# Two-layer encoder with windowed attention, spatial gating and convolved feed-forward

A Trainium2 kernel in Tile, and a series of changes to it. Each change is traced through the code, then its result is given.

Each layer projects a normed input into attention and a spatial gating unit, adds both through `w_o` to the residual `xr`, then runs an up projection, a convolved gate and a down projection. Projection weights arrive by DMA in `rawp`; ScalarE rounds them into `hip`, VectorE leaves the remainder in `lop`, and TensorE sums three float32r products in PSUM. Activations live in `slots`, and steps queued in `waiting` are traced inside later matmul blocks by `let_in`. The feed-forward runs in two `HALVES`: `up_in` fills `ys` and `mixes`, and `down_blocks` lists plain blocks and sevenfold blocks, which do two row blocks by two column blocks with seven products instead of eight. Semaphores and slots follow from tracked accesses, and all SBUF pools share a partition of 224 KiB, the size that the Trainium skill states on the page "SBUF — State Buffer".

## The inputs

The reference program's inputs, by name, type and shape:

~~~text
x: float32 [1, 256, 2048]
norm1_g: float32 [2, 2048]
w_in: float32 [2, 2048, 3584]
q_norm_g: float32 [2, 128]
k_norm_g: float32 [2, 128]
sink: float32 [2, 8]
sgu_ln_g: float32 [2, 1024]
sgu_ln_b: float32 [2, 1024]
w_s: float32 [2, 8, 128, 128]
b_s: float32 [2, 8, 128]
attn_out_g: float32 [2, 1024]
sgu_out_g: float32 [2, 1024]
w_o: float32 [2, 2048, 2048]
norm2_g: float32 [2, 2048]
w_up: float32 [2, 2048, 11264]
conv_w: float32 [2, 3, 11264]
conv_b: float32 [2, 11264]
w_down: float32 [2, 5632, 2048]
~~~

## The kernel

This version passes the check below.

~~~python
from contextlib import ExitStack
import concourse.bass as bass
import concourse.tile as tile
from concourse import mybir
from concourse.masks import make_identity
from concourse._compat import with_exitstack
F32 = mybir.dt.float32
F32R = mybir.dt.float32r
U16 = mybir.dt.uint16
AF = mybir.ActivationFunctionType
ALU = mybir.AluOpType
AX = mybir.AxisListType
P = 128
D = 2048
SEQ = 256
DEPTH = 2
DFF = 5632
HD = 128
NQ = 8
EPS = 1e-6
MASKED = -1e30
LOWEST = -3e38
NK = D // P
NF = DFF // P
W = 512
KB = 4
UW = 256
UB = 8
AHEAD = 100000
WARM = 10
HALVES = ((0, 20), (20, NF))
FAST = ((4, 8, 14), (4, 8, 14, 18))
def sevens(half, pair):
    return FAST[half] if half == 0 or pair == 0 else ()
def down_blocks(half, pair):
    f0, f1 = HALVES[half]
    c = (2 * pair, 2 * pair + 1)
    fast = sevens(half, pair)
    if not fast:
        return [((n,), tuple(range(k, min(k + KB, f1))), False) for n in c for k in range(f0, f1, KB)]
    plain = [k for k in range(f0, f1) if k - f0 - (k - f0) % 2 not in fast]
    out = []
    for i in range(0, len(plain), KB):
        ks = tuple(plain[i : i + KB])
        own = [((c[0],), ks, False), ((c[1],), ks, False)]
        if i // KB < len(fast):
            k = f0 + fast[i // KB]
            own.insert(1 if i + KB < len(plain) else 0, (c, (k, k + 1), True))
        out += own
    return out
C_N1, C_AG, C_SG, C_N2, C_CW = 0, 16, 24, 32, 48
N_COL = 48 + 4 * 2 * NF
R_QG, R_KG, R_SINK, R_LG, R_LB, R_BS = 0, 128, 256, 264, 264 + 1024, 264 + 2048
@with_exitstack
def encoder(ctx: ExitStack, tc: tile.TileContext, xT, x, w_in, w_gu, w_o, w_up, w_down, wsT, pcol, prow, rope, out):
    nc = tc.nc
    pool = lambda name, bufs, **kw: ctx.enter_context(tc.tile_pool(name=name, bufs=bufs, **kw))
    const = pool("const", 1)
    lay = pool("lay", 2)
    slots = pool("slots", 48)
    evp = pool("evp", 4)
    rawp = pool("rawp", 4)
    hip = pool("hip", 3)
    lop = pool("lop", 3)
    scr = pool("scr", 4)
    small = pool("small", 2)
    mmp = pool("mmp", 3, space=bass.MemoryType.PSUM)
    tpp = pool("tpp", 2, space=bass.MemoryType.PSUM)
    def sl(shape, dt=F32):
        return slots.tile(shape, dt, tag="sl", name="sl")
    def row():
        return sl([P, W])
    def ev():
        return evp.tile([P, 2, SEQ], F32, tag="ev", name="ev")
    def sc(shape):
        return scr.tile(shape, F32, tag="sc", name="sc")
    def st(shape, tag):
        return small.tile(shape, F32, tag=tag, name=tag)
    def mm():
        return mmp.tile([P, 2, W], F32, tag="mm", name="mm")
    def tp(shape):
        return tpp.tile(shape, F32, tag="tp", name="tp")
    xr = const.tile([P, 2, D], F32, tag="xr", name="xr")
    def urgent():
        return tc.high_priority(offset=AHEAD)
    def load_first(dst, src):
        tc.keep_in_program_order(nc.sync.dma_start(dst, src))
    with urgent():
        pc = lay.tile([P, N_COL], F32, tag="pc", name="pc")
        nc.scalar.dma_start(pc[:, :C_CW], pcol[0, :, :C_CW])
    ones = const.tile([P, P], F32, tag="ones", name="ones")
    with urgent():
        nc.vector.memset(ones, 1.0)
        warm = tp([P, P])
        for _ in range(WARM):
            nc.tensor.matmul(warm, ones, ones, start=True, stop=True)
        xs = [sl([P, 2, SEQ]) for _ in range(2)]
        first_raws = [rawp.tile([P, 4 * W], F32, tag="raw", name="raw") for _ in range(2)]
        for k in range(KB):
            load_first(xs[k // 2][:, k % 2, :], xT[:, k, :])
            load_first(first_raws[0][:, k * W : (k + 1) * W], w_in[0, 2, :, k * W : (k + 1) * W])
        for k in range(KB):
            load_first(first_raws[1][:, k * W : (k + 1) * W], w_in[0, 0, :, k * W : (k + 1) * W])
    mhalf = const.tile([P, 8], F32, tag="mhalf", name="mhalf")
    nc.scalar.activation(mhalf, ones[:, :8], AF.Copy, scale=-0.5)
    def hi_tile():
        return hip.tile([P, 4 * W], F32R, tag="hi", name="hi")
    def raw_tile():
        return rawp.tile([P, 4 * W], F32, tag="raw", name="raw")
    def lo_tile():
        return lop.tile([P, 4 * W], F32R, tag="lo", name="lo")
    def lo_part(lo, part, hi):
        nc.vector.tensor_tensor(out=lo, in0=part, in1=hi.bitcast(F32), op=ALU.subtract)
    def split_weights(src, loaded=None, step=4 * W):
        n = src.shape[-1]
        with urgent():
            raw = loaded
            if raw is None:
                raw = raw_tile()
                nc.sync.dma_start(raw[:, :n], src)
            hi, lo = hi_tile(), lo_tile()
            for a in range(0, n, step):
                cs = slice(a, min(a + step, n))
                nc.scalar.activation(hi[:, cs], raw[:, cs], AF.Copy)
                lo_part(lo[:, cs], raw[:, cs], hi[:, cs])
        return hi, lo
    def latest(engine=mybir.EngineType.PE):
        return next(i for i in reversed(nc.cur_bb.bb.instructions) if i.engine == engine)
    waiting = []
    def after(n, step):
        waiting.append(step if n == 0 else lambda: after(n - 1, step))
    def let_in():
        for step in waiting[:]:
            waiting.remove(step)
            with tc.issue_after(latest()), urgent():
                step()
    def rows_by_cols(ps, acts, src, first, last, raw=None, apart=False):
        hi, lo = split_weights(src, raw, 4 * W if raw is None else W)
        def product(m, kk, part):
            w = (hi if part < 2 else lo)[:, kk * W : (kk + 1) * W]
            nc.tensor.matmul(
                ps[m], acts[kk][:, part % 2, m * P : (m + 1) * P], w,
                start=first and kk == 0 and part == 0, stop=last and kk == KB - 1 and part == 2,
            )
        if apart:
            for m in range(2):
                for kk in range(KB):
                    for part in range(3):
                        product(m, kk, part)
            return
        for kk in range(KB):
            for m in range(2):
                product(m, kk, 0)
                product(m, kk, 1)
            for m in range(2):
                product(m, kk, 2)
            if kk == 1:
                let_in()
    def direct(ps, acts, src, fresh, done, apart=False):
        hi, lo = split_weights(src)
        def product(m, kk, part):
            w = (hi if part < 2 else lo)[:, kk * W : (kk + 1) * W]
            first = m not in fresh
            fresh.add(m)
            nc.tensor.matmul(
                ps[m], acts[kk][:, part % 2, m * P : (m + 1) * P], w,
                start=first, stop=done and kk == len(acts) - 1 and part == 2,
            )
        if apart:
            for m in range(2):
                for kk in range(len(acts)):
                    for part in range(3):
                        product(m, kk, part)
            return
        for kk in range(len(acts)):
            for m in range(2):
                product(m, kk, 0)
                product(m, kk, 1)
            for m in range(2):
                product(m, kk, 2)
            if kk == 1:
                let_in()
    def mixed(y):
        t = y.rearrange("p a (m t) -> p (a m) t", t=P)
        e = ev().rearrange("p a (m t) -> p (a m) t", t=P)
        a21 = t[:, 1:2, :].to_broadcast([P, 2, P])
        nc.vector.tensor_tensor(out=e[:, 0:2, :], in0=a21, in1=t[:, 0:4:3, :], op=ALU.subtract)
        nc.vector.tensor_tensor(out=e[:, 2, :], in0=t[:, 0, :], in1=e[:, 1, :], op=ALU.subtract)
        nc.vector.tensor_tensor(out=e[:, 3, :], in0=t[:, 2, :], in1=e[:, 2, :], op=ALU.subtract)
        return parts(e.rearrange("p a t -> p (a t)"), [P, W])
    def seven(left, right, more, acts, mix, src, used_left, used_right, first, last):
        with urgent():
            raw = raw_tile()
            nc.sync.dma_start(raw, src)
            sums = raw_tile()
            hi, lo, his, los = hi_tile(), lo_tile(), hi_tile(), lo_tile()
            nc.scalar.activation(hi[:, : 3 * W], raw[:, : 3 * W], AF.Copy)
            b = raw.rearrange("p (g c) -> p g c", c=W)
            s = sums.rearrange("p (g c) -> p g c", c=W)
            b12 = b[:, 3:4, :].to_broadcast([P, 2, W])
            nc.vector.tensor_tensor(out=s[:, 0:2, :], in0=b12, in1=b[:, 0:3:2, :], op=ALU.add)
            nc.vector.tensor_tensor(out=s[:, 2, :], in0=s[:, 0, :], in1=b[:, 2, :], op=ALU.add)
            nc.vector.tensor_tensor(out=s[:, 3, :], in0=s[:, 2, :], in1=b[:, 1, :], op=ALU.add)
            nc.scalar.activation(his, sums, AF.Copy)
            lo_part(lo[:, : 3 * W], raw[:, : 3 * W], hi[:, : 3 * W])
            lo_part(los, sums, his)
        def own(kk, m):
            return [acts[kk][:, j, m * P : (m + 1) * P] for j in range(2)]
        def mix_of(j):
            return [t[:, j * P : (j + 1) * P] for t in mix]
        used_more = set() if first else set(range(4))
        for ps, used, m, a, w, g in (
            (left, used_left, 0, own(1, 0), (hi, lo), 1),
            (right, used_right, 0, mix_of(3), (hi, lo), 2),
            (more, used_more, 0, own(0, 0), (hi, lo), 0),
            (more, used_more, 1, mix_of(2), (his, los), 2),
            (more, used_more, 2, mix_of(1), (his, los), 0),
            (more, used_more, 3, mix_of(0), (his, los), 1),
            (left, used_left, 1, own(1, 1), (his, los), 3),
        ):
            cs = slice(g * W, (g + 1) * W)
            new = m not in used
            used.add(m)
            nc.tensor.matmul(ps[m], a[0], w[0][:, cs], start=new, stop=False)
            nc.tensor.matmul(ps[m], a[1], w[0][:, cs], start=False, stop=False)
            nc.tensor.matmul(ps[m], a[0], w[1][:, cs], start=False, stop=ps is more and last)
    def seven_out(more, c):
        t, v, r = ev(), ev(), ev()
        t, v, r = [a.rearrange("p a b -> p (a b)") for a in (t, v, r)]
        l, h = slice(c * W, (c + 1) * W), slice((c + 1) * W, (c + 2) * W)
        with urgent():
            nc.scalar.copy(t, more[0])
            nc.vector.tensor_tensor(out=v, in0=t, in1=more[1], op=ALU.subtract)
            nc.vector.tensor_tensor(out=r, in0=more[2], in1=v, op=ALU.subtract)
            nc.vector.tensor_tensor(out=xr[:, 1, l], in0=xr[:, 1, l], in1=more[3], op=ALU.subtract)
            nc.vector.tensor_tensor(out=xr[:, 1, h], in0=xr[:, 1, h], in1=more[3], op=ALU.add)
        nc.vector.tensor_tensor(out=xr[:, 0, l], in0=xr[:, 0, l], in1=t, op=ALU.add)
        nc.vector.tensor_tensor(out=xr[:, 1, l], in0=xr[:, 1, l], in1=v, op=ALU.add)
        nc.vector.tensor_tensor(
            out=xr[:, :, h], in0=xr[:, :, h], in1=r.unsqueeze(1).to_broadcast([P, 2, W]), op=ALU.add
        )
    def take(steps):
        for step in steps:
            with tc.issue_after(latest()):
                step()
    def unit(acts, w, steps=()):
        ps = mm()
        his, los = [], []
        for b in range(0, NK, UB):
            h, lo = split_weights(w[:, b * UW : (b + UB) * UW])
            his.append(h)
            los.append(lo)
        def tile_of(tiles, k, i):
            c = k % UB * UW + i * P
            return tiles[k // UB][:, c : c + P]
        for k in range(NK):
            for i in range(2):
                x1 = acts[k].rearrange("p a b -> p (a b)")
                nc.tensor.matmul(ps[:, i, :], tile_of(his, k, i), x1, start=k == 0, stop=False)
            if k == 5:
                let_in()
        for i in range(2):
            for k in range(NK):
                nc.tensor.matmul(
                    ps[:, i, :SEQ], tile_of(los, k, i), acts[k][:, 0, :], start=False, stop=k == NK - 1
                )
                if i == 0 and k == 1:
                    take(steps)
        return ps
    def joined(ps):
        with urgent():
            rest = ev()
            nc.scalar.copy(rest, ps[:, :, SEQ:])
            s = ev()
            nc.vector.tensor_tensor(out=s, in0=ps[:, :, :SEQ], in1=rest, op=ALU.add)
        return s
    def split_act(src, g):
        t = sl([P, 2, SEQ], F32R)
        nc.scalar.activation(t[:, 0, :], src, AF.Copy, scale=g)
        nc.vector.scalar_tensor_tensor(
            out=t[:, 1, :], in0=src, scalar=g, in1=t[:, 0, :].bitcast(F32), op0=ALU.mult, op1=ALU.subtract
        )
        return t
    def split_plain(src):
        t = sl([P, 2, SEQ], F32R)
        nc.scalar.activation(t[:, 0, :], src, AF.Copy)
        nc.vector.tensor_tensor(out=t[:, 1, :], in0=src, in1=t[:, 0, :].bitcast(F32), op=ALU.subtract)
        return t
    def parts(src, shape):
        hi, lo = sl(shape, F32R), sl(shape, F32R)
        nc.scalar.activation(hi, src, AF.Copy)
        nc.vector.tensor_tensor(out=lo, in0=src, in1=hi.bitcast(F32), op=ALU.subtract)
        return hi, lo
    def matmul3(out, a, b, start=True, stop=True):
        nc.tensor.matmul(out, a[0], b[0], start=start, stop=False)
        nc.tensor.matmul(out, a[0], b[1], start=False, stop=False)
        nc.tensor.matmul(out, a[1], b[0], start=False, stop=stop)
    def add_squares(acc, src, first):
        if first:
            nc.scalar.activation(acc, src, AF.Square)
        else:
            junk = sc([P, 2, SEQ])
            nc.scalar.activation(junk, src, AF.Square)
            nc.vector.tensor_tensor(out=acc, in0=acc, in1=junk, op=ALU.add)
    def inv_rms(sums, n, tag, width, r=None):
        v = st([P, width], tag + "v")
        nc.vector.tensor_scalar(v, sums, 1.0 / n, EPS, op0=ALU.mult, op1=ALU.add)
        r = st([P, width], tag + "r") if r is None else r
        nc.gpsimd.tensor_tensor(out=r, in0=v, in1=mhalf[:, :width], op=ALU.pow)
        return r
    def inv_rms_cols(acc, n, tag):
        nc.vector.tensor_tensor(out=acc[:, 0, :], in0=acc[:, 0, :], in1=acc[:, 1, :], op=ALU.add)
        got = st([P, 2], tag + "r")
        def turned():
            t = tp([P, 2, P])
            for m in range(2):
                nc.tensor.transpose(t[:, m, :], acc[:, 0, m * P : (m + 1) * P], ident)
            v = st([P, 2], tag + "s")
            nc.vector.tensor_reduce(out=v, in_=t, axis=AX.X, op=ALU.add)
            inv_rms(v, n, tag, 2, got)
        waiting.append(turned)
        return got
    def sum_squares(ssq, c, by_vector=False):
        for m in range(2):
            junk = sc([P, W])
            rows = xr[:, m, c * W : (c + 1) * W]
            if by_vector:
                nc.vector.tensor_tensor_reduce(
                    out=junk, in0=rows, in1=rows, scale=1.0, scalar=0.0,
                    op0=ALU.mult, op1=ALU.add, accum_out=ssq[:, m, c : c + 1],
                )
            else:
                nc.scalar.activation(junk, rows, AF.Square, accum_out=ssq[:, m, c : c + 1])
    def inv_rms_rows(ssq, tag):
        v = st([P, 2], tag + "s")
        nc.vector.tensor_reduce(out=v, in_=ssq, axis=AX.X, op=ALU.add)
        return inv_rms(v, D, tag, 2)
    def as_rows(r):
        rb = lay.tile([P, SEQ], F32, tag="rb", name="rb")
        def turned():
            t = tp([P, SEQ])
            for m in range(2):
                nc.tensor.transpose(t[:, m * P : (m + 1) * P], r[:, m : m + 1].to_broadcast([P, P]), ident)
            nc.scalar.copy(rb, t)
        waiting.append(turned)
        return rb
    def layer_params(l, eng):
        pc = lay.tile([P, N_COL], F32, tag="pc", name="pc")
        eng.dma_start(pc[:, :C_CW], pcol[l, :, :C_CW])
        return pc
    def layer_params_rest(l, pc, eng):
        qk = lay.tile([P, 264], F32, tag="qk", name="qk")
        eng.dma_start(qk, prow[l : l + 1, 0:264].partition_broadcast(P))
        eng.dma_start(pc[:, C_CW:], pcol[l, :, C_CW:])
        return qk
    def rope_tables(qk, ropes):
        tabs = []
        for g0 in (R_QG, R_KG):
            t = sl([P, 2, 2, HD])
            for m in range(2):
                nc.vector.tensor_tensor(out=t[:, 0, m, :], in0=ropes[:, 0, m, :], in1=qk[:, g0 : g0 + HD], op=ALU.mult)
                for a, b in ((0, 64), (64, 0)):
                    nc.vector.tensor_tensor(
                        out=t[:, 1, m, a : a + 64],
                        in0=ropes[:, 1, m, a : a + 64],
                        in1=qk[:, g0 + b : g0 + b + 64],
                        op=ALU.mult,
                    )
            tabs.append(t)
        nsink = lay.tile([P, NQ], F32, tag="nsink", name="nsink")
        nc.vector.tensor_scalar_mul(nsink, qk[:, R_SINK : R_SINK + NQ], -1.0)
        return tabs, nsink
    def gating_tables(l):
        ws = [sl([P, 4, P]) for _ in range(2)]
        for i in range(2):
            nc.sync.dma_start(ws[i], wsT[l, :, 4 * i : 4 * i + 4, :])
        rows = []
        for r0 in (R_LG, R_LB, R_BS):
            for i in range(2):
                t = sl([P, W])
                nc.sync.dma_start(t, prow[l : l + 1, r0 + i * W : r0 + (i + 1) * W].partition_broadcast(P))
                rows.append(t)
        return ws, rows
    def apart(srcs):
        halves = []
        for src in srcs:
            h = sl([P, 2, 2 * P], U16)
            nc.scalar.copy(h, src.bitcast(U16).rearrange("p (n b) -> p b n", b=2))
            halves.append(h)
        return halves
    def sent(halves):
        tall = sl([P, 4, SEQ], U16)
        for m in range(2):
            nc.sync.dma_start_transpose(tall[:, :, m * P : (m + 1) * P], halves[m].rearrange("p b n -> p (b n)"))
        return tall
    def together(tall):
        t = sl([P, 2, SEQ])
        words = t.rearrange("p a b -> p (a b)").bitcast(U16).rearrange("p (n b) -> p b n", b=2)
        nc.scalar.copy(words, tall.rearrange("p (b a) n -> p b (a n)", b=2))
        return t
    def rotate(rows, m, nh, tab):
        v = rows.rearrange("p (h d) -> p h d", d=HD)
        a = sl([P, nh, HD])
        nc.vector.tensor_tensor(
            out=a, in0=v, in1=tab[:, 0, m, :].unsqueeze(1).to_broadcast([P, nh, HD]), op=ALU.mult
        )
        b = sl([P, nh, HD])
        for lo, hi in ((0, 64), (64, 0)):
            nc.vector.tensor_tensor(
                out=b[:, :, lo : lo + 64],
                in0=v[:, :, hi : hi + 64],
                in1=tab[:, 1, m, lo : lo + 64].unsqueeze(1).to_broadcast([P, nh, 64]),
                op=ALU.mult,
            )
        nc.vector.tensor_tensor(out=a, in0=a, in1=b, op=ALU.add)
        return a
    def head_squares(rows, nh, ms):
        sq = sc([P, nh * HD])
        nc.scalar.activation(sq, rows, AF.Square)
        nc.vector.tensor_reduce(out=ms, in_=sq.rearrange("p (h d) -> p h d", d=HD), axis=AX.X, op=ALU.add)
    def gained(tiles, g0, pc):
        return [split_act(t[:, i, :], pc[:, g0 + 2 * j + i : g0 + 2 * j + i + 1]) for j, t in enumerate(tiles) for i in range(2)]
    def attend(g, ps, r, kT, v, tab, qk, nsink, acc, pc, outs):
        ms = st([P, 2, 4], "qms")
        rot = []
        for m in range(2):
            q = row()
            with urgent():
                nc.scalar.activation(q, ps[:, m, :], AF.Copy, scale=r[:, m : m + 1])
            head_squares(q, 4, ms[:, m, :])
            rot.append(rotate(q, m, 4, tab))
        qr = inv_rms(ms.rearrange("p a b -> p (a b)"), HD, "q", 8)
        qs = st([P, 8], "qs")
        nc.vector.tensor_scalar_mul(qs, qr, HD**-0.5)
        rows = [rot[m].rearrange("p h d -> p (h d)") for m in range(2)]
        halves = [apart([rows[m][:, h : h + 2 * HD] for m in range(2)]) for h in (0, 2 * HD)]
        yield
        talls = [sent(h) for h in halves]
        yield
        qT = []
        for tall in talls:
            pq = parts(together(tall), [P, 2, SEQ])
            qT += [[v[:, i, :] for v in pq] for i in range(2)]
        yield
        scores = []
        for pr in range(2):
            nmx = st([P, 2, 2], "nmx")
            for i in range(2):
                h = 2 * pr + i
                t = tp([P, 2, SEQ])
                s = sl([P, 2, SEQ])
                for m in range(2):
                    matmul3(t[:, m, :], [v[:, m * P : (m + 1) * P] for v in qT[h]], [v[:, g, :] for v in kT])
                for m in range(2):
                    nc.vector.tensor_tensor_reduce(
                        out=s[:, m, :],
                        in0=t[:, m, :],
                        in1=mask[:, m, :],
                        scale=qs[:, 4 * m + h : 4 * m + h + 1],
                        scalar=LOWEST,
                        op0=ALU.add,
                        op1=ALU.max,
                        accum_out=nmx[:, i, m : m + 1],
                    )
                scores.append(s)
            h0 = 4 * g + 2 * pr
            sink = qk[:, R_SINK + h0 : R_SINK + h0 + 2].unsqueeze(2).to_broadcast([P, 2, 2])
            nsk = nsink[:, h0 : h0 + 2].unsqueeze(2).to_broadcast([P, 2, 2])
            nm = st([P, 2, 2], "nm")
            nc.vector.scalar_tensor_tensor(out=nm, in0=nmx, scalar=-1.0, in1=nsk, op0=ALU.mult, op1=ALU.min)
            es = st([P, 2, 2], "es")
            nc.vector.tensor_tensor(out=es, in0=nm, in1=sink, op=ALU.add)
            rs = st([P, 2, 2], "rs")
            for i in range(2):
                s = scores[2 * pr + i]
                for m in range(2):
                    nc.scalar.activation(s[:, m, :], s[:, m, :], AF.Exp, bias=nm[:, i, m : m + 1], accum_out=rs[:, i, m : m + 1])
            nc.scalar.activation(es, es, AF.Exp)
            nc.vector.tensor_tensor(out=rs, in0=rs, in1=es, op=ALU.add)
            rec = st([P, 2, 2], "rec")
            nc.vector.reciprocal(rec, rs)
            for i in range(2):
                s = scores[2 * pr + i]
                for m in range(2):
                    nc.vector.tensor_scalar_mul(s[:, m, :], s[:, m, :], rec[:, i, m : m + 1])
            yield
        for pr in range(2):
            pT = []
            for b in range(2):
                t = tp([P, 2, SEQ])
                for i in range(2):
                    for m in range(2):
                        nc.tensor.transpose(
                            t[:, i, m * P : (m + 1) * P], scores[2 * pr + i][:, m, b * P : (b + 1) * P], ident
                        )
                pT.append(parts(t.rearrange("p a b -> p (a b)"), [P, W]))
            yield
            t = tp([P, W])
            for b in range(2):
                matmul3(t, [w[:, g * HD : (g + 1) * HD] for w in v[b]], pT[b], b == 0, b == 1)
            o = sl([P, 2, SEQ])
            nc.scalar.copy(o.rearrange("p a b -> p (a b)"), t)
            add_squares(acc, o, g == 0 and pr == 0)
            outs.extend(gained([o], C_AG + 4 * g + 2 * pr, pc))
            yield
    qk = None
    ident = const.tile([P, P], F32, tag="ident", name="ident")
    make_identity(nc, ident)
    mask = const.tile([P, 2, SEQ], F32, tag="mask", name="mask")
    nc.gpsimd.memset(mask, 0.0)
    nc.gpsimd.affine_select(
        out=mask[:, 0, P:], in_=mask[:, 0, P:], compare_op=ALU.is_ge, fill=MASKED,
        base=0, pattern=[[-1, P]], channel_multiplier=1,
    )
    nc.gpsimd.affine_select(
        out=mask[:, 1, :P], in_=mask[:, 1, :P], compare_op=ALU.is_ge, fill=MASKED,
        base=0, pattern=[[1, P]], channel_multiplier=-1,
    )
    params = (pc, qk)
    hT = []
    def next_rows(c, gain, pcs, far=False):
        halves = [sl([P, 2, 2, SEQ], U16) for _ in range(2)]
        with urgent():
            for m in range(2):
                words = xr[:, m, c * W : (c + 1) * W].bitcast(U16)
                nc.scalar.copy(halves[m], words.rearrange("p (j n b) -> p j b n", j=2, b=2))
        tall = [sl([P, 4, SEQ], U16) for _ in range(2)]
        def asked():
            for j in range(2):
                for m in range(2):
                    half = halves[m][:, j, :, :].rearrange("p b n -> p (b n)")
                    nc.sync.dma_start_transpose(tall[j][:, :, m * P : (m + 1) * P], half)
            waiting.append(joined_halves if far else lambda: waiting.append(joined_halves))
        def joined_halves():
            for j in range(2):
                t = sl([P, 2, SEQ])
                words = t.rearrange("p a b -> p (a b)").bitcast(U16).rearrange("p (n b) -> p b n", b=2)
                nc.scalar.copy(words, tall[j].rearrange("p (b a) n -> p b (a n)", b=2))
                for i in range(2):
                    g = gain + 2 * (2 * c + j) + i
                    hT.append(split_act(t[:, i, :], pcs[:, g : g + 1]))
        waiting.append(asked)
    def first_rows(b):
        with urgent():
            for j in (2 * b, 2 * b + 1):
                if b:
                    t = sl([P, 2, SEQ])
                    nc.sync.dma_start(t, xT[:, 2 * j : 2 * j + 2, :])
                else:
                    t = xs[j]
                for i in range(2):
                    c = C_N1 + 2 * j + i
                    hT.append(split_act(t[:, i, :], pc[:, c : c + 1]))
    def residual(ps, c, r=None):
        with urgent():
            for m in range(2):
                to = xr[:, m, c * W : (c + 1) * W]
                if r is None:
                    nc.vector.tensor_tensor(out=to, in0=ps[m], in1=to, op=ALU.add)
                else:
                    nc.vector.scalar_tensor_tensor(
                        out=to, in0=ps[m], scalar=r[:, m : m + 1], in1=to, op0=ALU.mult, op1=ALU.add
                    )
    ssq = st([P, 2, 4], "ssq")
    NB = NK // KB
    for l in range(DEPTH):
        pc, qk = params
        acts = hT
        def in_rows(ps, c, b):
            src = w_in[l, c, :, b * KB * W : (b + 1) * KB * W]
            raw = first_raws.pop(0) if l == 0 and first_raws else None
            rows_by_cols(ps, acts[b * KB : b * KB + KB], src, b == 0, b == NB - 1, raw)
        psk, psq = mm(), mm()
        for b in range(NB):
            if l == 0:
                first_rows(b)
                with tc.issue_after(latest(mybir.EngineType.Activation)):
                    if b == 1:
                        ropes = const.tile([P, 2, 2, HD], F32, tag="ropes", name="ropes")
                        nc.scalar.dma_start(ropes, rope)
                        qk = layer_params_rest(0, pc, nc.scalar)
            if b == NB - 1:
                if l == 0:
                    with tc.issue_after(latest(mybir.EngineType.SP)), urgent():
                        for m in range(2):
                            nc.sync.dma_start(xr[:, m, :], x[:, m, :])
                    for c in range(4):
                        sum_squares(ssq, c)
                tabs, nsink = rope_tables(qk, ropes)
                r1 = inv_rms_rows(ssq, "x")
            in_rows([psk[:, m, :] for m in range(2)], 2, b)
            if l == 0:
                in_rows([psq[:, m, :] for m in range(2)], 0, b)
            elif b == NB - 2:
                in_rows([psq[:, m, :] for m in range(2)], 0, 0)
        if l:
            for b in range(1, NB):
                in_rows([psq[:, m, :] for m in range(2)], 0, b)
        acca = sl([P, 2, SEQ])
        atts = []
        kms = st([P, 2, 2], "kms")
        kv = []
        for m in range(2):
            t = sl([P, W])
            with urgent():
                nc.scalar.activation(t, psk[:, m, :], AF.Copy, scale=r1[:, m : m + 1])
            head_squares(t[:, : 2 * HD], 2, kms[:, m, :])
            kv.append(t)
        rk = inv_rms(kms.rearrange("p a b -> p (a b)"), HD, "k", 4)
        krot = []
        for m in range(2):
            a = rotate(kv[m][:, : 2 * HD], m, 2, tabs[1])
            nc.vector.tensor_tensor(
                out=a, in0=a, in1=rk[:, 2 * m : 2 * m + 2].unsqueeze(2).to_broadcast([P, 2, HD]), op=ALU.mult
            )
            krot.append(a)
        vs = [parts(kv[m][:, 2 * HD :], [P, 2 * HD]) for m in range(2)]
        kT = []
        khalves = apart([a.rearrange("p h d -> p (h d)") for a in krot])
        ktall = []
        def sent_keys():
            ktall.append(sent(khalves))
        def turned_keys():
            kT.extend(parts(together(ktall[0]), [P, 2, SEQ]))
        def chunk(c, steps):
            t = mm()
            ps = [t[:, m, :] for m in range(2)]
            for b in range(NB):
                in_rows(ps, c, b)
                take(steps[b])
            return t
        def group_steps(g, ps):
            it = attend(g, ps, r1, kT, vs, tabs[0], qk, nsink, acca, pc, atts)
            return lambda: next(it)
        first = group_steps(0, psq)
        first()
        ps = chunk(1, [[sent_keys], [turned_keys, first], [], [first]] if l else [[], [], [sent_keys, first], [turned_keys]])
        r1b = as_rows(r1)
        second = group_steps(1, ps)
        second()
        ws, lrows = gating_tables(l)
        vn = []
        stats = st([P, 2, 2, 6], "bns")
        for i in range(2):
            if l:
                between = [[[first], [first], [], [first]], [[first, second], [first], [second, first], [second]]]
            else:
                between = [[[first], [first], [first], [second]], [[second], [], [first], [first]]]
            ps = chunk(3 + i, between[i])
            for m in range(2):
                t = row()
                with urgent():
                    nc.scalar.activation(t, ps[:, m, :], AF.Copy, scale=r1[:, m : m + 1])
                nc.scalar.activation(t, t, AF.Gelu_apprx_tanh)
                nc.vector.bn_stats(out=stats[:, m, i, :], in_=t)
                vn.append(t)
        mv = st([P, 2, 2], "mv")
        for m in range(2):
            nc.vector.bn_aggr(out=mv[:, m, :], in_=stats[:, m, :, :])
        var = st([P, 2], "lnv")
        nc.vector.tensor_scalar_add(var, mv[:, :, 1], EPS)
        rstd = st([P, 2], "lnr")
        nc.gpsimd.tensor_tensor(out=rstd, in0=var, in1=mhalf[:, :2], op=ALU.pow)
        r1b2 = r1b.unsqueeze(1).to_broadcast([P, 2, SEQ])
        sg, fs = [], []
        def gated(u, mid, end):
            s = joined(unit(acts, w_gu[l, u], mid))
            take(end)
            with urgent():
                nc.vector.tensor_tensor(out=s, in0=s, in1=r1b2, op=ALU.mult)
                t = sl([P, 2, SEQ])
                nc.scalar.activation(t, s, AF.Gelu_apprx_tanh)
            sg.append(t)
        def spatial(u):
            i, a = u // 2, 2 * (u % 2)
            f = tp([P, 2, SEQ])
            for h in range(2):
                for m in range(2):
                    nc.tensor.matmul(
                        f[:, h, m * P : (m + 1) * P],
                        vn[2 * i + m][:, (a + h) * P : (a + h + 1) * P],
                        ws[i][:, a + h, :],
                        start=True,
                        stop=True,
                    )
            s = sl([P, 2, SEQ])
            bs = lrows[4 + i].rearrange("p (h q) -> p h q", q=P)
            for m in range(2):
                ms = slice(m * P, (m + 1) * P)
                nc.vector.tensor_tensor(out=s[:, :, ms], in0=f[:, :, ms], in1=bs[:, a : a + 2, :], op=ALU.add)
            fs.append(s)
        def normal(i):
            for m in range(2):
                t = vn[2 * i + m]
                nc.vector.tensor_scalar(t, t, mv[:, m, 0:1], rstd[:, m : m + 1], op0=ALU.subtract, op1=ALU.mult)
                nc.vector.tensor_tensor(out=t, in0=t, in1=lrows[i], op=ALU.mult)
                nc.vector.tensor_tensor(out=t, in0=t, in1=lrows[2 + i], op=ALU.add)
        accs = sl([P, 2, SEQ])
        def gate(u):
            with urgent():
                nc.vector.tensor_tensor(out=sg[u], in0=sg[u], in1=fs[u], op=ALU.mult)
                add_squares(accs, sg[u], u == 0)
        if l:
            gated(0, [second], [])
            normal(0)
            gated(1, [second], [second])
            normal(1)
            gated(2, [second, lambda: spatial(0)], [second])
            gated(3, [lambda: spatial(1)], [lambda: spatial(2)])
        else:
            gated(0, [second], [first])
            gated(1, [second, first], [])
            normal(0)
            gated(2, [second, lambda: spatial(0)], [second])
            normal(1)
            gated(3, [second, lambda: spatial(1)], [second, lambda: spatial(2)])
        waiting.append(lambda: spatial(3))
        gates = []
        hT = []
        ssq = st([P, 2, 4], "ssq")
        def out_rows(half, c, r):
            t = mm()
            ps = [t[:, m, :] for m in range(2)]
            for b in range(2):
                src = w_o[l, c, :, (half * 2 + b) * KB * W : (half * 2 + b + 1) * KB * W]
                rows_by_cols(ps, (atts, gates)[half][b * KB : b * KB + KB], src, b == 0, b == 1)
            residual(ps, c, r)
        ra = inv_rms_cols(acca, D // 2, "a")
        for c in range(4):
            if c == 1:
                for u in range(4):
                    gate(u)
                with urgent():
                    gates.extend(gained(sg, C_SG, pc))
            if c == 2:
                rs = inv_rms_cols(accs, D // 2, "s")
            out_rows(0, c, ra)
        for c in range(4):
            out_rows(1, c, rs)
            next_rows(c, C_N2, pc, c == 3)
            sum_squares(ssq, c, True)
        acts2 = hT
        more = l + 1 < DEPTH
        if more:
            pc1 = layer_params(l + 1, nc.sync)
            params = (pc1, layer_params_rest(l + 1, pc1, nc.sync))
        r2 = inv_rms_rows(ssq, "y")
        def convolved(s, ch):
            t = sc([P, 2, SEQ])
            for i in range(2):
                col = lambda j: pc[:, C_CW + j * 2 * NF + ch + i : C_CW + j * 2 * NF + ch + i + 1]
                nc.scalar.activation(t[:, i, :], s[:, i, :], AF.Identity, bias=col(3), scale=col(1))
                nc.vector.scalar_tensor_tensor(
                    out=t[:, i, 1:], in0=s[:, i, : SEQ - 1], scalar=col(0), in1=t[:, i, 1:], op0=ALU.mult, op1=ALU.add
                )
                nc.vector.scalar_tensor_tensor(
                    out=t[:, i, : SEQ - 1], in0=s[:, i, 1:], scalar=col(2), in1=t[:, i, : SEQ - 1], op0=ALU.mult, op1=ALU.add
                )
            return t
        def up_rows(ps, n, j, b):
            src = w_up[l, n * (NF // 4) + j, :, b * KB * W : (b + 1) * KB * W]
            rows_by_cols([ps[:, m, :] for m in range(2)], acts2[b * KB : b * KB + KB], src, b == 0, b == NB - 1)
        def leave(ps, then):
            halves = []
            for m in range(2):
                rows = ev().rearrange("p a b -> p (a b)")
                with urgent():
                    nc.scalar.activation(rows, ps[:, m, :], AF.Copy, scale=r2[:, m : m + 1])
                h = sl([P, 2, 2, SEQ], U16)
                nc.scalar.copy(h, rows.bitcast(U16).rearrange("p (j n b) -> p j b n", j=2, b=2))
                halves.append(h)
            tall = [sl([P, 4, SEQ], U16) for _ in range(2)]
            def asked():
                for j in range(2):
                    for m in range(2):
                        half = halves[m][:, j, :, :].rearrange("p b n -> p (b n)")
                        nc.sync.dma_start_transpose(tall[j][:, :, m * P : (m + 1) * P], half)
                after(2, lambda: then(tall))
            waiting.append(asked)
        def gate_and_up(j, ys, mixes):
            g = []
            def gate_in(tall):
                g.extend(together(t) for t in tall)
            def up_in(tall):
                for i in range(2):
                    u = together(tall[i])
                    f = 4 * j + 2 * i
                    y = sl([P, 2, SEQ])
                    nc.scalar.activation(y, convolved(g[i], f), AF.Silu)
                    t = convolved(u, NF + f)
                    nc.vector.tensor_tensor(out=y, in0=y, in1=t, op=ALU.mult)
                    for k in range(2):
                        ys.append(split_plain(y[:, k, :]))
                    if len(ys) - 2 in FAST[half]:
                        mixes[len(ys) - 2] = mixed(y)
            if j == 0:
                pss = [mm(), mm()]
                for b in range(NB):
                    for n in range(2):
                        up_rows(pss[n], n, j, b)
                        if b == NB - 1:
                            leave(pss[n], (gate_in, up_in)[n])
                return
            for n in range(2):
                ps = mm()
                for b in range(NB):
                    up_rows(ps, n, j, b)
                leave(ps, (gate_in, up_in)[n])
        w_at = 0
        for half, (f0, f1) in enumerate(HALVES):
            ys, mixes = [], {}
            for j in range(f0 // 4, f1 // 4):
                gate_and_up(j, ys, mixes)
            last = f1 == NF
            if last and more:
                hT = []
                ssq = st([P, 2, 4], "ssq")
            def done(c, ps, end):
                if not (last and not more):
                    residual(ps, c)
                    if last:
                        next_rows(c, C_N1, params[0], c < 3)
                        sum_squares(ssq, c)
                    return
                for m in range(2):
                    step = W // 2 if end and m else W
                    for a in range(0, W, step):
                        to = xr[:, m, c * W + a : c * W + a + step]
                        with urgent():
                            nc.vector.tensor_tensor(out=to, in0=ps[m][:, a : a + step], in1=to, op=ALU.add)
                        (nc.scalar if end and a else nc.sync).dma_start(out[:, m, c * W + a : c * W + a + step], to)
            for group in range(2):
                fast = sevens(half, group)
                blocks = down_blocks(half, group)
                sums, fresh = {}, {}
                n_fast = 0
                for n, (cs, ks, sevenfold) in enumerate(blocks):
                    end = last and not more and cs[0] == 3
                    for c in cs:
                        if c not in sums:
                            t = None if end else mm()
                            sums[c] = [tp([P, W]) for _ in range(2)] if end else [t[:, m, :] for m in range(2)]
                            fresh[c] = set()
                    src = w_down[l, :, w_at : w_at + len(cs) * len(ks) * W]
                    w_at += len(cs) * len(ks) * W
                    acts = [ys[k - f0] for k in ks]
                    if sevenfold:
                        if n_fast == 0:
                            t = mm()
                            extra = [t[:, 0, :], t[:, 1, :], tp([P, W]), tp([P, W])]
                        seven(
                            sums[cs[0]], sums[cs[1]], extra, acts, mixes[ks[0] - f0], src,
                            fresh[cs[0]], fresh[cs[1]], n_fast == 0, n_fast == len(fast) - 1,
                        )
                        n_fast += 1
                        if n_fast == len(fast):
                            seven_out(extra, cs[0])
                        continue
                    c = cs[0]
                    finished = not any(c in b[0] for b in blocks[n + 1 :])
                    direct(sums[c], acts, src, fresh[c], finished, end and finished)
                    if finished:
                        done(c, sums[c], end)
def kernel(x, norm1_g, w_in, q_norm_g, k_norm_g, sink, sgu_ln_g, sgu_ln_b, w_s, b_s,
           attn_out_g, sgu_out_g, w_o, norm2_g, w_up, conv_w, conv_b, w_down):
    import numpy as np
    import concourse.bacc as bacc
    from concourse.bass_utils import run_bass_kernel_spmd
    a = lambda v: np.asarray(v)
    L = DEPTH
    def blocks(w, n):
        w = w.reshape(L, -1, P, w.shape[2] // n, n).transpose(0, 3, 2, 1, 4)
        return np.ascontiguousarray(w.reshape(L, w.shape[1], P, -1))
    def down(w):
        w = w.reshape(L, NF, P, 4, W)
        places = []
        for half in range(2):
            for pair in range(2):
                for cs, ks, fast in down_blocks(half, pair):
                    if fast:
                        places += [(ks[0], cs[0]), (ks[1], cs[0]), (ks[1], cs[1]), (ks[0], cs[1])]
                    else:
                        places += [(k, cs[0]) for k in ks]
        ks, cs = (np.array(v) for v in zip(*places))
        w = w[:, ks, :, cs, :].transpose(1, 2, 0, 3)
        return np.ascontiguousarray(w.reshape(L, P, -1))
    def cols(v):
        return a(v).reshape(L, -1, P).transpose(0, 2, 1)
    wi = a(w_in)
    NG = 3 * W
    xf = a(x).reshape(SEQ, D)
    arrays = {
        "xT": np.ascontiguousarray(xf.T.reshape(NK, P, SEQ).transpose(1, 0, 2)),
        "x": np.ascontiguousarray(xf.reshape(2, P, D).transpose(1, 0, 2)),
        "w_in": blocks(np.concatenate([wi[:, :, :NG], wi[:, :, NG + D // 2 :]], axis=2), W),
        "w_gu": blocks(wi[:, :, NG : NG + D // 2], UW),
        "w_o": blocks(a(w_o), W),
        "w_up": blocks(a(w_up), W),
        "w_down": down(a(w_down)),
        "wsT": np.ascontiguousarray(a(w_s).transpose(0, 3, 1, 2)),
        "pcol": np.ascontiguousarray(
            np.concatenate(
                [cols(norm1_g), cols(attn_out_g), cols(sgu_out_g), cols(norm2_g), cols(conv_w), cols(conv_b)], axis=2
            )
        ),
        "prow": np.ascontiguousarray(
            np.concatenate(
                [a(q_norm_g), a(k_norm_g), a(sink), a(sgu_ln_g), a(sgu_ln_b), a(b_s).reshape(L, -1)], axis=1
            )
        ),
    }
    freq = (10000.0 ** (-np.arange(0, HD, 2, dtype=np.float64) / HD)).astype(np.float32)
    ang = (np.arange(SEQ, dtype=np.float32)[:, None] * freq[None, :]).astype(np.float64)
    cos, sin = np.cos(ang).astype(np.float32), np.sin(ang).astype(np.float32)
    rope = np.stack([np.concatenate([cos, cos], 1), np.concatenate([-sin, sin], 1)])
    arrays["rope"] = np.ascontiguousarray(rope.reshape(2, 2, P, HD).transpose(2, 0, 1, 3))
    nc = bacc.Bacc("TRN2", target_bir_lowering=False, num_devices=1, dynamic_dma_scratch_size=1024)
    args = [
        nc.dram_tensor(f"in_{n}", v.shape, mybir.dt.from_np(v.dtype), kind="ExternalInput").ap() for n, v in arrays.items()
    ]
    out = nc.dram_tensor("out_x", (P, 2, D), F32, kind="ExternalOutput").ap()
    with tile.TileContext(nc) as tc:
        encoder(tc, *args, out)
    r = run_bass_kernel_spmd(nc, [{f"in_{n}": v for n, v in arrays.items()}], core_ids=[0])
    return np.ascontiguousarray(np.asarray(r.results[0]["out_x"]).transpose(1, 0, 2)).reshape(x.shape)
~~~

## The check

Each version is built for the chip and then run in the instruction-level simulator with its race detector on. The run must end, and the outputs must be finite and agree with the reference within bounds. A version can fail by a data race (a PSUM bank conflict among them), a semaphore race, a deadlock, NaN or inf, wrong values, a read of memory that it has not written, or a refusal by the build. The simulator fills memory that was never written with NaN and refuses most reads of bytes that still belong to an earlier tile. Tile gives a tile its slot at its first write; tiles of one tag take their slots in the order in which the code first writes them, while other ready work may be reordered; a deadlock over slots is found when the kernel is built.

## Change 1, to the kernel above

~~~diff
--- before.py
+++ after.py
@@ -28,8 +28,8 @@
 UB = 8
 AHEAD = 100000
 WARM = 10
-HALVES = ((0, 20), (20, NF))
-FAST = ((4, 8, 14), (4, 8, 14, 18))
+HALVES = ((0, 24), (24, NF))
+FAST = ((4, 8, 14, 18), (4, 8, 14))
 def sevens(half, pair):
     return FAST[half] if half == 0 or pair == 0 else ()
 def down_blocks(half, pair):
@@ -57,11 +57,12 @@
     pool = lambda name, bufs, **kw: ctx.enter_context(tc.tile_pool(name=name, bufs=bufs, **kw))
     const = pool("const", 1)
     lay = pool("lay", 2)
-    slots = pool("slots", 48)
+    slots = pool("slots", 53)
     evp = pool("evp", 4)
-    rawp = pool("rawp", 4)
+    rawp = pool("rawp", 3)
     hip = pool("hip", 3)
     lop = pool("lop", 3)
+    sump = pool("sump", 1)
     scr = pool("scr", 4)
     small = pool("small", 2)
     mmp = pool("mmp", 3, space=bass.MemoryType.PSUM)
@@ -103,27 +104,39 @@
             load_first(first_raws[1][:, k * W : (k + 1) * W], w_in[0, 0, :, k * W : (k + 1) * W])
     mhalf = const.tile([P, 8], F32, tag="mhalf", name="mhalf")
     nc.scalar.activation(mhalf, ones[:, :8], AF.Copy, scale=-0.5)
+    def lo_part(lo, part, hi):
+        nc.vector.tensor_tensor(out=lo, in0=part, in1=hi.bitcast(F32), op=ALU.subtract)
     def hi_tile():
         return hip.tile([P, 4 * W], F32R, tag="hi", name="hi")
+    def lo_tile():
+        return lop.tile([P, 4 * W], F32R, tag="lo", name="lo")
     def raw_tile():
         return rawp.tile([P, 4 * W], F32, tag="raw", name="raw")
-    def lo_tile():
-        return lop.tile([P, 4 * W], F32R, tag="lo", name="lo")
-    def lo_part(lo, part, hi):
-        nc.vector.tensor_tensor(out=lo, in0=part, in1=hi.bitcast(F32), op=ALU.subtract)
-    def split_weights(src, loaded=None, step=4 * W):
+    def split_weights(src, loaded=None, later=None, step=4 * W):
         n = src.shape[-1]
         with urgent():
             raw = loaded
             if raw is None:
                 raw = raw_tile()
                 nc.sync.dma_start(raw[:, :n], src)
-            hi, lo = hi_tile(), lo_tile()
+            hi = hi_tile()
+            lo = lo_tile() if later is None else None
             for a in range(0, n, step):
                 cs = slice(a, min(a + step, n))
                 nc.scalar.activation(hi[:, cs], raw[:, cs], AF.Copy)
-                lo_part(lo[:, cs], raw[:, cs], hi[:, cs])
+                if later is None:
+                    lo_part(lo[:, cs], raw[:, cs], hi[:, cs])
+            if later is not None:
+                later.append((raw[:, :n], hi[:, :n]))
         return hi, lo
+    def split_later(later):
+        los = []
+        with urgent():
+            for part, hi in later:
+                lo = lo_tile()
+                lo_part(lo[:, : part.shape[-1]], part, hi)
+                los.append(lo)
+        return los
     def latest(engine=mybir.EngineType.PE):
         return next(i for i in reversed(nc.cur_bb.bb.instructions) if i.engine == engine)
     waiting = []
@@ -135,7 +148,7 @@
             with tc.issue_after(latest()), urgent():
                 step()
     def rows_by_cols(ps, acts, src, first, last, raw=None, apart=False):
-        hi, lo = split_weights(src, raw, 4 * W if raw is None else W)
+        hi, lo = split_weights(src, raw, None, 4 * W if raw is None else W)
         def product(m, kk, part):
             w = (hi if part < 2 else lo)[:, kk * W : (kk + 1) * W]
             nc.tensor.matmul(
@@ -192,8 +205,8 @@
         with urgent():
             raw = raw_tile()
             nc.sync.dma_start(raw, src)
-            sums = raw_tile()
             hi, lo, his, los = hi_tile(), lo_tile(), hi_tile(), lo_tile()
+            sums = sump.tile([P, 4 * W], F32, tag="sums", name="sums")
             nc.scalar.activation(hi[:, : 3 * W], raw[:, : 3 * W], AF.Copy)
             b = raw.rearrange("p (g c) -> p g c", c=W)
             s = sums.rearrange("p (g c) -> p g c", c=W)
~~~

The change makes the first half of `HALVES` the longer one and swaps `FAST`, gives `slots` 53 buffers and `rawp` three, moves `sums` of `seven` into a new pool `sump`, and adds an unused deferred path to `split_weights`. Two things are to be checked: whether `slots` covers the first half's peak of live tiles, and whether all SBUF pools together fit in a partition.

When the last up unit of the first half leaves, `slots` holds 16 tiles of `acts2`, 20 of `ys`, 8 of `mixes` (four `FAST` rows, two tiles each), and 2 each in `g`, `halves` and `tall`. That is 50, and the transposes release `halves` before `together` asks for more. The 53 buffers cover it.

The pools share 224 KiB per partition. `const` takes 21.03 KiB: `xr` 16, `mask` and `ropes` 2 each, `ones` and `ident` 0.5 each, `mhalf` 32 bytes. `lay` takes 7.25. An `sl` tile is 2 KiB, so `slots` takes 106; `evp` takes 8. Tiles of `4 * W` floats are 8 KiB, so `rawp`, `hip` and `lop` take 24 each, and the one `sums` tile of `sump` takes 8. The running sum is 222.28 KiB.

`scr` is opened next, with four 2 KiB tiles. Less than 1.72 KiB is left and 8 KiB is needed; the sum would be 230.28 KiB. The build cannot place `scr` and refuses the kernel.

Verdict: the build refuses it.

Result: the version was refused by the build.

~~~text
ValueError: Not enough space for pool "scr" with 8 kb per partition, max_allocated=0 in MemoryType.SB. There was 0.5625 kb per partition left
  Pool allocated at kernel.py:57
  line 936, in kernel: encoder(tc, *args, out)
~~~

## Change 2, to the kernel above

~~~diff
--- before.py
+++ after.py
@@ -28,8 +28,8 @@
 UB = 8
 AHEAD = 100000
 WARM = 10
-HALVES = ((0, 20), (20, NF))
-FAST = ((4, 8, 14), (4, 8, 14, 18))
+HALVES = ((0, 24), (24, NF))
+FAST = ((4, 8, 14, 18), (4, 8, 14))
 def sevens(half, pair):
     return FAST[half] if half == 0 or pair == 0 else ()
 def down_blocks(half, pair):
~~~

The change gives the first half of `HALVES` 24 row blocks and the second 20, swaps the two tuples of `FAST`, and leaves all pools as they are. Two things are to be checked: whether `down_blocks` names entries of `ys` and `mixes` only after `up_in` has filled them, and whether the 48 buffers of `slots` cover `acts2`, `ys`, `mixes` and the transients of the first half.

`acts = [ys[k - f0] for k in ks]` runs as each block is traced. Rows 20 to 23 come from the sixth `up_in`, which `after(2, lambda: then(tall))` brings into the fourth `direct` block; their own blocks follow the fourth sevenfold one. `mixes[18]` comes from the fifth `up_in`. This place holds.

Before the sixth `up_in`, `slots` holds 16 `acts2` tiles, which the second half still reads, 20 `ys`, 8 `mixes`, 2 in `g` and 2 in `halves`: 48 of 48. `convolved` on `g[0]` writes only a `scr` tile, so `g[0]` can go and `tall[0]` takes its slot. `tall[1]` finds none.

`halves` waits for the transposes into `tall[1]`. `tall[0]` waits for `together`, whose `sl` tile is first written after `tall[1]`. `g[1]` waits for a `scr` tile ordered behind `convolved(u, NF + f)`, which needs that `together`. The blocks on rows 20 to 23 keep two of three `hip` buffers; the second pair's first `seven` takes the third and lacks `his`, so every `ys` and `mixes` tile keeps a reader. The circle is closed.

Verdict: it deadlocks.

Result: the version deadlocked.

~~~text
DeadlockException: Deadlock detected!
Tile sl_4350 (needed by I-4372, InstDmaTransposeAnt from kernel.py::777) is waiting for a slot of tag 'sl' (without tag= or offset=, a tile's tag is its name) of pool 'slots' (bufs=48); all of that tag's slots are held by sl_2217, sl_2220, sl_2225, sl_2228, sl_2310, sl_2313, sl_2318, sl_2321, sl_2415, sl_2418, sl_2423, sl_2426, sl_2465, sl_2468, sl_2473, sl_2476, sl_2831, sl_2834, sl_2856, sl_2859, sl_3155, sl_3158, sl_3165, sl_3166, sl_3188, sl_3191, sl_3487, sl_3490, sl_3497, sl_3498, sl_3520, sl_3523, sl_3819, sl_3822, sl_3844, sl_3847, sl_3854, sl_3855, sl_4151, sl_4154, sl_4176, sl_4179,  [cut]
[cut]
~~~

## Change 3, to the kernel above

~~~diff
--- before.py
+++ after.py
@@ -57,11 +57,12 @@
     pool = lambda name, bufs, **kw: ctx.enter_context(tc.tile_pool(name=name, bufs=bufs, **kw))
     const = pool("const", 1)
     lay = pool("lay", 2)
-    slots = pool("slots", 48)
+    slots = pool("slots", 53)
     evp = pool("evp", 4)
-    rawp = pool("rawp", 4)
+    rawp = pool("rawp", 3)
     hip = pool("hip", 3)
     lop = pool("lop", 3)
+    sump = pool("sump", 1)
     scr = pool("scr", 4)
     small = pool("small", 2)
     mmp = pool("mmp", 3, space=bass.MemoryType.PSUM)
~~~

The change raises `slots` from 48 to 53 buffers, lowers `rawp` from four to three, and opens a pool `sump` from which no tile is taken. Two things are to be checked: whether the pools at their new sizes fit in an SBUF partition, and whether three `rawp` buffers suffice while `seven` holds both `raw` and `sums`.

`const` takes 21.03 KiB (`xr` 16, `mask` and `ropes` 2 each, `ones` and `ident` 0.5 each, `mhalf` 32 bytes) and `lay` takes 7.25. An `sl` tile is 2 KiB, so 53 buffers take 106 KiB, ten more than 48. Three `raw` tiles of 8 KiB take 24, eight fewer than four. `evp` and `scr` take 8 each, `hip` and `lop` 24 each, and `sump`, with no tile, takes nothing. The sum is 222.28 KiB of 224.

`small` is the last SBUF pool. Its 28 tags of one 32-byte unit and `bns` with 96 bytes make 992 bytes, twice: 1.94 KiB. The sum is 224.22 KiB, before `dynamic_dma_scratch_size=1024` takes its part. `small` has no room, and the build refuses the kernel.

In `seven`, `raw` and `sums` take two of the three `rawp` buffers. No matmul reads them; the last reader is `lo_part(los, sums, his)`, and the third buffer takes the next load. That place holds.

Verdict: the build refuses it.

Result: the version was refused by the build.

~~~text
ValueError: Not enough space for pool "small" with 1.9375 kb per partition, max_allocated=0 in MemoryType.SB. There was 0.5625 kb per partition left
  Pool allocated at kernel.py:57
  line 924, in kernel: encoder(tc, *args, out)
~~~

## Change 4, to the kernel above

~~~diff
--- before.py
+++ after.py
@@ -57,11 +57,12 @@
     pool = lambda name, bufs, **kw: ctx.enter_context(tc.tile_pool(name=name, bufs=bufs, **kw))
     const = pool("const", 1)
     lay = pool("lay", 2)
-    slots = pool("slots", 48)
+    slots = pool("slots", 53)
     evp = pool("evp", 4)
-    rawp = pool("rawp", 4)
+    rawp = pool("rawp", 3)
     hip = pool("hip", 3)
     lop = pool("lop", 3)
+    sump = pool("sump", 1)
     scr = pool("scr", 4)
     small = pool("small", 2)
     mmp = pool("mmp", 3, space=bass.MemoryType.PSUM)
@@ -103,27 +104,39 @@
             load_first(first_raws[1][:, k * W : (k + 1) * W], w_in[0, 0, :, k * W : (k + 1) * W])
     mhalf = const.tile([P, 8], F32, tag="mhalf", name="mhalf")
     nc.scalar.activation(mhalf, ones[:, :8], AF.Copy, scale=-0.5)
+    def lo_part(lo, part, hi):
+        nc.vector.tensor_tensor(out=lo, in0=part, in1=hi.bitcast(F32), op=ALU.subtract)
     def hi_tile():
         return hip.tile([P, 4 * W], F32R, tag="hi", name="hi")
+    def lo_tile():
+        return lop.tile([P, 4 * W], F32R, tag="lo", name="lo")
     def raw_tile():
         return rawp.tile([P, 4 * W], F32, tag="raw", name="raw")
-    def lo_tile():
-        return lop.tile([P, 4 * W], F32R, tag="lo", name="lo")
-    def lo_part(lo, part, hi):
-        nc.vector.tensor_tensor(out=lo, in0=part, in1=hi.bitcast(F32), op=ALU.subtract)
-    def split_weights(src, loaded=None, step=4 * W):
+    def split_weights(src, loaded=None, later=None, step=4 * W):
         n = src.shape[-1]
         with urgent():
             raw = loaded
             if raw is None:
                 raw = raw_tile()
                 nc.sync.dma_start(raw[:, :n], src)
-            hi, lo = hi_tile(), lo_tile()
+            hi = hi_tile()
+            lo = lo_tile() if later is None else None
             for a in range(0, n, step):
                 cs = slice(a, min(a + step, n))
                 nc.scalar.activation(hi[:, cs], raw[:, cs], AF.Copy)
-                lo_part(lo[:, cs], raw[:, cs], hi[:, cs])
+                if later is None:
+                    lo_part(lo[:, cs], raw[:, cs], hi[:, cs])
+            if later is not None:
+                later.append((raw[:, :n], hi[:, :n]))
         return hi, lo
+    def split_later(later):
+        los = []
+        with urgent():
+            for part, hi in later:
+                lo = lo_tile()
+                lo_part(lo[:, : part.shape[-1]], part, hi)
+                los.append(lo)
+        return los
     def latest(engine=mybir.EngineType.PE):
         return next(i for i in reversed(nc.cur_bb.bb.instructions) if i.engine == engine)
     waiting = []
@@ -135,7 +148,7 @@
             with tc.issue_after(latest()), urgent():
                 step()
     def rows_by_cols(ps, acts, src, first, last, raw=None, apart=False):
-        hi, lo = split_weights(src, raw, 4 * W if raw is None else W)
+        hi, lo = split_weights(src, raw, None, 4 * W if raw is None else W)
         def product(m, kk, part):
             w = (hi if part < 2 else lo)[:, kk * W : (kk + 1) * W]
             nc.tensor.matmul(
~~~

The change adds a `later` parameter to `split_weights` and an uncalled `split_later`, sets `slots` to 53 and `rawp` to three buffers, and opens an unused pool `sump`. Two things are to be checked: whether every caller of `split_weights` still binds `step` correctly and receives a written `lo`, and whether the resized pools fit in an SBUF partition.

`rows_by_cols` passes four arguments by position, `src, raw, None, 4 * W if raw is None else W`, which bind to `src`, `loaded`, `later` and `step`. `direct` and `unit` pass the source alone. `later` is None in all three, so `lo = lo_tile() if later is None else None` yields a tile and `lo_part(lo[:, cs], raw[:, cs], hi[:, cs])` fills it for every `cs`. Each caller receives a written `lo`.

The pools fill in the order of opening. `const` takes 21.03 KiB and `lay` 7.25, together 28.28. `slots` takes 53 tiles of 2 KiB, 106, and `evp` 8: 142.28. `rawp`, `hip` and `lop` have three tiles of 8 KiB each, 72 in all: 214.28. `sump` gives out no tile and adds nothing. `scr` adds 8: 222.28.

`small` has 29 tags, 28 padded to one 32-byte unit and `bns` of 96 bytes, with two buffers each: 1984 bytes, 1.94 KiB. That reaches 224.22 KiB where a partition has 224, and `dynamic_dma_scratch_size=1024` also comes out of those. `small` does not fit, so the build refuses the kernel.

Verdict: the build refuses it.

Result: the version was refused by the build.

~~~text
ValueError: Not enough space for pool "small" with 1.9375 kb per partition, max_allocated=0 in MemoryType.SB. There was 0.5625 kb per partition left
  Pool allocated at kernel.py:57
  line 936, in kernel: encoder(tc, *args, out)
~~~

## Change 5, to the kernel above

~~~diff
--- before.py
+++ after.py
@@ -29,7 +29,8 @@
 AHEAD = 100000
 WARM = 10
 HALVES = ((0, 20), (20, NF))
-FAST = ((4, 8, 14), (4, 8, 14, 18))
+FAST = ((4, 8, 12), (4, 8, 12, 16))
+AFTER = (2, 4, 5, 6)
 def sevens(half, pair):
     return FAST[half] if half == 0 or pair == 0 else ()
 def down_blocks(half, pair):
@@ -39,15 +40,10 @@
     if not fast:
         return [((n,), tuple(range(k, min(k + KB, f1))), False) for n in c for k in range(f0, f1, KB)]
     plain = [k for k in range(f0, f1) if k - f0 - (k - f0) % 2 not in fast]
-    out = []
-    for i in range(0, len(plain), KB):
-        ks = tuple(plain[i : i + KB])
-        own = [((c[0],), ks, False), ((c[1],), ks, False)]
-        if i // KB < len(fast):
-            k = f0 + fast[i // KB]
-            own.insert(1 if i + KB < len(plain) else 0, (c, (k, k + 1), True))
-        out += own
-    return out
+    own = [((n,), tuple(plain[i : i + KB]), False) for i in range(0, len(plain), KB) for n in c]
+    for i, k in enumerate(fast):
+        own.insert(AFTER[i] + i, (c, (f0 + k, f0 + k + 1), True))
+    return own
 C_N1, C_AG, C_SG, C_N2, C_CW = 0, 16, 24, 32, 48
 N_COL = 48 + 4 * 2 * NF
 R_QG, R_KG, R_SINK, R_LG, R_LB, R_BS = 0, 128, 256, 264, 264 + 1024, 264 + 2048
~~~

The change moves the later sevenfold pairs in `FAST` to earlier rows and has `down_blocks` list all plain blocks first, then insert the sevenfold ones at positions from `AFTER`. Two things are to be checked: whether each block's `ys` and `mixes` entries exist when it is traced, and whether every sevenfold block precedes the final plain block of both its columns, where `done` is called.

In half 0, plain rows 0–3, 6, 7, 10, 11 and 14–19 give four groups, two blocks each. `own.insert(AFTER[i] + i, ...)` inserts at 2, 5 and 7: two blocks, pair 4, two blocks, pair 8, one block, pair 12, three blocks. The half's last `up_in` is queued when the list starts; the first `direct` block asks for its transposes, two more count down, the fourth runs it. Rows 16–19 therefore exist before the block on 14–17, and `mixes[12]` dates from the fourth `up_in`. In half 1 the fourth `direct` block of the first pair fills rows 20–23 of the half, which that pair reads in its last group and the other pair later; `mixes[16]` comes from the fifth `up_in`.

`done` is reached only after a plain block. In half 0, pair 12 is followed by `c[1]`, `c[0]`, `c[1]`. In half 1, pair 16 goes in at 9, leaving exactly `c[0]` and `c[1]` behind it. The other pair of half 1 has plain blocks only. Every column thus ends on a plain block with `finished` true, and `down` packs weights from the same list, so `w_at` agrees.

Verdict: it passes the check.

Result: the version passed the check.
